# A change to a kernel

A Trainium2 kernel in Tile. Each change is traced through the code before it is run; then its result is given, and at the end why.

## The inputs

From the reference program:

~~~python
D_MODEL = 2048
BATCH = 1
SEQ = 256
DEPTH = 1
ATTN_HEADS = 8
HEAD_DIM = 128
ATTN_WIDTH = ATTN_HEADS * HEAD_DIM
REC_WIDTH = D_MODEL - ATTN_WIDTH
MIX_WIDTH = ATTN_WIDTH + REC_WIDTH
REC_BLOCKS = 8
REC_BLOCK = REC_WIDTH // REC_BLOCKS
CONV_WIDTH = 4
LRU_C = 8.0
IN_COLS = 3 * ATTN_WIDTH + 2 * REC_WIDTH
DILATED_PATTERNS = ((128, 1), (512, 4), (2048, 16))
ROPE_THETA = 10000.0
NEG_INF = -1e30
PEER_HEADS = 8
PEER_NKEYS = 128
PEER_EXPERTS = PEER_NKEYS * PEER_NKEYS
PEER_QDIM = 256
PEER_HALF = PEER_QDIM // 2
PEER_TOPK = 16
PEER_CHUNK = 128
DN_ALPHA = (2.0 * DEPTH) ** 0.25
DN_BETA = (8.0 * DEPTH) ** -0.25
LN_EPS = 1e-5
kernel_name = 'hymba_rglru_dilated_attn_peer'
_first_inputs = setup_inputs
_narrow_inputs = setup_inputs
~~~

The reference program's inputs, by name, type and shape:

~~~text
x: float32 [1, 256, 2048]
positions: int32 [1, 256]
w_in: float32 [1, 2048, 5120]
conv_w: float32 [1, 4, 1024]
conv_b: float32 [1, 1024]
rg_w_a: float32 [1, 8, 128, 128]
rg_b_a: float32 [1, 1024]
rg_w_x: float32 [1, 8, 128, 128]
rg_b_x: float32 [1, 1024]
lru_lambda: float32 [1, 1024]
gn_attn: float32 [1, 1024]
gn_rec: float32 [1, 1024]
w_out: float32 [1, 2048, 2048]
ln1_g: float32 [1, 2048]
ln1_b: float32 [1, 2048]
peer_wq: float32 [1, 2048, 2048]
peer_keys1: float32 [1, 128, 128]
peer_keys2: float32 [1, 128, 128]
peer_u: float32 [1, 16384, 2048]
peer_v: float32 [1, 16384, 2048]
ln2_g: float32 [1, 2048]
ln2_b: float32 [1, 2048]
~~~

## The kernel

This version passes the check below. Parts that the changes do not touch are left out, as marked.

~~~python
import math
from contextlib import ExitStack
import numpy as np
import concourse.bass as bass
import concourse.tile as tile
from concourse import mybir
from concourse._compat import with_exitstack
F32 = mybir.dt.float32
F32R = mybir.dt.float32r
F16 = mybir.dt.float16
I32 = mybir.dt.int32
U32 = mybir.dt.uint32
AF = mybir.ActivationFunctionType
ALU = mybir.AluOpType
AX = mybir.AxisListType
PSUM = bass.MemoryType.PSUM
P = 128
D = 2048
ND = D // P
T = 256
NT = T // P
H = 8
HD = 128
KTOP = 16
NK = 128
ALPHA = 2.0 ** 0.25
EPS = 1e-5
EPS_SCALED = EPS / math.sqrt(2.0)
MASK = -1e30
LOWEST = -3.0e38
CAND = [(a, b) for a in range(KTOP) for b in range(KTOP) if (a + 1) * (b + 1) <= KTOP]
NCAND = len(CAND)
CSEG = []
for _a in range(5):
    CSEG.append((sum((KTOP // (i + 1)) for i in range(_a)), _a, 1, KTOP // (_a + 1)))
CSEG.append((CSEG[-1][0] + CSEG[-1][3], 5, 3, 2))
CSEG.append((CSEG[-1][0] + 6, 8, 8, 1))
V_CONVW, V_CONVB, V_BA, V_BX, V_LAM, V_GNA, V_GNR, V_G1, V_B1 = 0, 32, 40, 48, 56, 64, 72, 80, 96
NVEC = 112
TWO_PI = 2.0 * math.pi
TURN_SCALE = float(np.nextafter(np.float32(TWO_PI), np.float32(0)))
PIECE_LOG = (20, 9, -2)
RND = 1.5 * 2.0 ** 23
GATE_SCALE = 2.0 ** 15
D0 = 48
LISTS = {"A": (0, D0, 28, 9, 38), "B": (D0, NK, 45, 16, 62)}
WQ_EVERY, WQ_TICK = 4, 2.0
U_EVERY, U_TICK, C_TICK, MIX_SPAN, M_EVERY, F_EVERY = 1000, 3.6, 2.6, 1.0, 1, 2
L_EVERY, L_TICK, M_TICK = 1000, 0.7, 1.0
PRE, HOTS, ROWS = 0, 4, 5
RAWS, HIS, LOS = 4, 4, 3
SEND_RATE, SEND_RATE_1 = 0.8, 0.25
def _turn_parts(scale):
    f = (scale / TWO_PI) % 1.0
    if f > 0.5:
        f -= 1.0
    hi = round(f * 2.0 ** 12) / 2.0 ** 12
    mid = round((f - hi) * 2.0 ** 24) / 2.0 ** 24
    lo = f - hi - mid
    return hi, mid, lo
@with_exitstack
def hybrid_layer_kernel(ctx: ExitStack, tc: tile.TileContext, t):
    nc = tc.nc
    dve, act, pool, pe = nc.vector, nc.scalar, nc.gpsimd, nc.tensor
    const = ctx.enter_context(tc.tile_pool(name="const", bufs=1))
    big = ctx.enter_context(tc.tile_pool(name="big", bufs=1))
    stream = ctx.enter_context(tc.tile_pool(name="stream", bufs=3))
    psum = ctx.enter_context(tc.tile_pool(name="psum", bufs=8, space=PSUM))
    dram = ctx.enter_context(tc.tile_pool(name="dram", bufs=1, space=bass.MemoryType.DRAM))
    def bank(name):
        return psum.tile([P, 512], F32, tag="ps", name=name)
    sides = []
    def side(gen, rate=None):
        sides.append([gen, 0.0, rate])
    def tick(n=1.0):
        for s in list(sides):
            s[1] += n if s[2] is None else s[2]
            while s[1] > 0:
                c = next(s[0], None)
                if c is None:
                    sides.remove(s)
                    break
                s[1] -= c
    def flush():
        while sides:
            tick()
    def load(src):
        raw = stream.tile([P, 1024], F32, tag="raw", name="raw", bufs=RAWS)
        nc.sync.dma_start(raw, src)
        return raw
    def weights(src, eng=None):
        return split(load(src), eng)
    def split(raw, eng=None):
        hi = stream.tile([P, 1024], F32R, tag="hi", name="hi", bufs=HIS)
        lo = stream.tile([P, 1024], F32R, tag="lo", name="lo", bufs=LOS)
        act.copy(hi, raw)
        (eng or dve).tensor_sub(lo, raw, hi.bitcast(F32))
        return hi, lo
    def mm3(out, ah, al, bh, bl, start, stop):
        pe.matmul(out, ah, bh, start=start, stop=False)
        pe.matmul(out, al, bh, start=False, stop=False)
        pe.matmul(out, ah, bl, start=False, stop=stop)
    xhl = big.tile([P, ND, 2, T], F32R, tag="act", name="xhl")
    def load_x(u):
        raw = load(t["xT"][u])
        hi = xhl[:, 4 * u:4 * u + 4, 0, :]
        r3 = raw.rearrange("p (d t) -> p d t", d=4)
        act.copy(hi, r3)
        dve.tensor_sub(xhl[:, 4 * u:4 * u + 4, 1, :], r3, hi.bitcast(F32))
    front = ExitStack()
    misc = front.enter_context(tc.tile_pool(name="misc", bufs=1))
    small = front.enter_context(tc.tile_pool(name="small", bufs=2))
    fr = front.enter_context(tc.tile_pool(name="front", bufs=1))
    def f8(shape, name, dt=F32):
        return fr.tile(shape, dt, tag="f8", name=name, bufs=11)
    ident = const.tile([P, P], F32, name="ident")
    identr = const.tile([P, P], F32R, name="identr")
    vec = const.tile([P, NVEC], F32, name="vec")
    keysT = const.tile([P, 2, NK], F32, name="keysT")
    iota = const.tile([P, NK], F32, name="iota")
    pidx = const.tile([P, 1], F32, name="pidx")
    mult_c = misc.tile([P, 384], F32, name="mult_c")
    bias_c = misc.tile([P, 384], F32, name="bias_c")
    pos_i = misc.tile([P, NT], I32, name="pos_i")
    freq = misc.tile([P, 64], F32, name="freq")
    rope = misc.tile([P, 2, NT, 2, 2, 64], F32, name="rope")
    def setup():
        pool.memset(ident, 1.0)
        pool.affine_select(ident, ident, pattern=[[-1, P]], compare_op=ALU.is_equal, fill=0.0, base=0,
                           channel_multiplier=1)
        pool.tensor_copy(identr, ident)
        pool.iota(iota, pattern=[[1, NK]], base=0, channel_multiplier=0, allow_small_or_imprecise_dtypes=True)
        pool.iota(pidx, pattern=[[0, 1]], base=0, channel_multiplier=1, allow_small_or_imprecise_dtypes=True)
        nc.sync.dma_start(pos_i, t["positions"])
        nc.sync.dma_start(freq, t["freq"].partition_broadcast(P))
# ... lines 136 to 140 left out
        pos_f = misc.tile([P, NT], F32, name="pos_f")
        dve.tensor_copy(pos_f, pos_i)
        RW = [P, NT, 64]
        ang, acc, piece, tr, rd, fine = (misc.tile(RW, F32, name=n) for n in
# ... lines 145 to 147 left out
        def wrap(x):
            dve.tensor_scalar(rd, x, RND, RND, op0=ALU.add, op1=ALU.subtract)
            dve.tensor_sub(x, x, rd)
        for j, lg in enumerate(PIECE_LOG):
            hi, mid, lo = _turn_parts(2.0 ** lg)
            m = RND * 2.0 ** lg
            inv = 2.0 ** -lg
            dve.tensor_scalar(piece, ang, m, m, op0=ALU.add, op1=ALU.subtract)
            dve.tensor_sub(ang, ang, piece)
            dst = acc if j == 0 else tr
            dve.tensor_scalar(dst, piece, hi * inv, None, op0=ALU.mult)
            wrap(dst)
# ... lines 160 to 177 left out
    def rsqrt(dst, src, scale, eps, post, pl, tag):
        w = list(src.shape)
        y = pl.tile(w, F32, tag=tag + "y", name="rs_y", bufs=1)
        q = pl.tile(w, F32, tag=tag + "q", name="rs_q", bufs=1)
        dve.tensor_scalar(y, src, scale, eps, op0=ALU.mult, op1=ALU.add)
        act.activation(q, y, AF.Sqrt, bias=0.0, scale=1.0)
        dve.reciprocal(dst, q)
        dve.tensor_tensor(q, dst, dst, op=ALU.mult)
        dve.tensor_tensor(q, q, y, op=ALU.mult)
        dve.tensor_scalar(q, q, -0.5 * post, 1.5 * post, op0=ALU.mult, op1=ALU.add)
        dve.tensor_tensor(dst, dst, q, op=ALU.mult)
# ... lines 189 to 192 left out
        ps = [bank(f"{name}{i}") for i in range(NT)]
# ... lines 194 to 205 left out
    def rotate(ps, which, half):
        dst = f8([P, 4, T], f"{'qk'[which]}T{half}")
        qkT[which, half] = dst
        rot = []
        for i in range(NT):
            src = ps[i].rearrange("p (h d) -> p h d", h=4)
            A = small.tile([P, 4, HD], F32, tag="ropeA", name="ropeA")
            B = small.tile([P, 4, HD], F32, tag="ropeB", name="ropeB", bufs=1)
# ... lines 214 to 228 left out
    PART = ((0, 128), (128, 384))
    def attend(half, ps):
# ... lines 231 to 236 left out
        for pair in range(2):
# ... lines 238 to 245 left out
            for h in hs:
                sc = scs[h]
                s = small.tile([P, 384], F32, tag="s", name="s")
                mx = small.tile([P, NT], F32, tag="mx", name="mx")
                p = small.tile([P, 384], F32, tag="p", name="p")
                den = small.tile([P, NT], F32, tag="den", name="den")
# ... lines 252 to 254 left out
                nmx = small.tile([P, NT], F32, tag="nmx", name="nmx")
# ... lines 256 to 268 left out
            for h in hs:
# ... lines 270 to 272 left out
                pT[h] = small.tile([P, 384], F32, tag="pT", name="pT")
# ... lines 274 to 287 left out
    def attn_mix():
        ssq = misc.tile([P, NT], F32, name="ssq")
        ra = misc.tile([P, NT], F32, name="ra")
# ... lines 291 to 301 left out
        for i in range(NT):
            for q in range(2):
# ... lines 304 to 306 left out
                raw = small.tile([P, 4, P], F32, tag="ropeA", name="mraw")
# ... lines 308 to 313 left out
    sp2 = const.tile([P, 8], F32, name="sp2")
    sp4 = const.tile([P, 8], F32, name="sp4")
    hb = const.tile([P, 16], F32, name="hb")
    ones = const.tile([P, P], F32, name="ones")
    def decay():
        lam = vec[:, V_LAM:V_LAM + 8]
        e1, e2, e3 = (misc.tile([P, 8], F32, name=n) for n in ("e1", "e2", "e3"))
# ... lines 321 to 323 left out
        act.activation(e1, e1, AF.Tanh, bias=0.0, scale=1.0 / 32.0)
# ... lines 325 to 344 left out
    def pair(ps, wh, wl, sl, m, dt):
        if dt:
            pe.matmul(ps[:, 0:T], wl[:, sl], m[:, dt, 0, :], start=False, stop=False)
        pe.matmul(ps, wh[:, sl], m[:, dt].rearrange("p a t -> p (a t)"), start=dt == 0, stop=dt == ND - 1)
        if not dt:
            pe.matmul(ps[:, 0:T], wl[:, sl], m[:, dt, 0, :], start=False, stop=False)
    def fold(dst, ps, pl):
        tmp = pl.tile([P, T], F32, tag="fold", name="fold")
        act.copy(tmp, ps[:, T:2 * T])
        dve.tensor_tensor(dst, ps[:, 0:T], tmp, op=ALU.add)
    wg = f8([P, 2, 8, P], "wg")
    rg = {}
    def inputs_of(n, ps):
        xr = small.tile([P, T], F32, tag="xr", name="xr")
# ... lines 359 to 367 left out
        gp = bank("gp")
# ... lines 369 to 378 left out
        nt = small.tile([P, T], F32, tag="xr", name="nt")
# ... lines 380 to 393 left out
    def gate_of(n, ps):
        ge, rec, sqp = rg["ge"], rg["rec"], rg["sqp"]
        fold(ge[:, n, :], ps, small)
        act.activation(ge[:, n, :], ge[:, n, :], AF.Gelu_apprx_tanh, bias=0.0, scale=1.0)
        yield 1
        dve.tensor_tensor(rec[:, n, :], rec[:, n, :], ge[:, n, :], op=ALU.mult)
        act.activation(sqp[:, n, :], rec[:, n, :], AF.Square, bias=0.0, scale=1.0)
        yield 1
        if n == 7:
            yield from rec_mix()
    mixR = []
    def rec_mix():
# ... lines 406 to 409 left out
        rr = misc.tile([P, T], F32, name="rr")
        rsqrt(rr, ssp[:, 0:T], 1.0 / (H * HD), EPS, 1.0 / ALPHA, small, "rr")
        yield 1
        for n in range(8):
            dve.scalar_tensor_tensor(rec[:, n, :], rec[:, n, :], vec[:, V_GNR + n:V_GNR + n + 1], rr,
                                     op0=ALU.mult, op1=ALU.mult)
            act.copy(mixR[0][:, n, :], rec[:, n, :])
            dve.tensor_sub(mixR[1][:, n, :], rec[:, n, :], mixR[0][:, n, :].bitcast(F32))
            if n % 2:
                yield 1
    side(setup())
    def recur(ns):
        for n in ns:
            ps = bank("rec")
            for q in range(2):
                wh, wl = weights(t["w_rec"][n, q])
                for j in range(8):
                    pair(ps, wh, wl, slice(j * P, (j + 1) * P), xhl, 8 * q + j)
                tick()
            side(inputs_of(n, ps) if n < 8 else gate_of(n - 8, ps))
    for half in range(2):
        for which in range(2):
            ps = project(3 * half + which, "qk"[which])
            side(rotate(ps, which, half))
            if half == 0 and which == 1:
                nc.sync.dma_start(wg, t["w_gate"])
                side(decay())
        ps = project(3 * half + 2, "v")
        if half:
            def both(ps=ps):
                yield from attend(1, ps)
                yield from attn_mix()
            side(both())
        else:
            side(attend(0, ps))
            for k in ("xc", "tA", "tI", "dd", "rec"):
                rg[k] = f8([P, 8, T], k)
        recur(range(4 * half, 4 * half + 4))
    for k in ("ge", "sqp"):
        rg[k] = f8([P, 8, T], k)
# ... lines 450 to 452 left out
    st = misc.tile([P, NT, 4, 6], F32, name="st")
    zp = {}
    def project_out(nch, part):
        if part == 0:
            zp[nch] = [bank(f"z{i}") for i in range(NT)]
        mix = mixA if part == 0 else mixR
        for g in range(4):
            wh, wl = weights(t["w_out"][nch, 4 * part + g])
            for i in range(NT):
                for j in range(2):
                    k = 2 * g + j
                    mm3(zp[nch][i], mix[0][:, k, i * P:(i + 1) * P], mix[1][:, k, i * P:(i + 1) * P],
                        wh[:, j * 512:(j + 1) * 512], wl[:, j * 512:(j + 1) * 512],
                        start=part == 0 and k == 0, stop=part == 1 and k == 7)
            tick()
        if part == 0:
            for i in range(NT):
                for j in range(4):
                    for hl in range(2):
                        pe.matmul(zp[nch][i][:, j * P:(j + 1) * P], xhl[:, 4 * nch + j, hl, i * P:(i + 1) * P],
                                  identr, start=False, stop=False)
    def evac_out(nch):
        for i in range(NT):
            dve.bn_stats(st[:, i, nch, :], zp[nch][i])
            act.copy(z[i][:, nch * 512:(nch + 1) * 512], zp[nch][i])
    project_out(0, 0)
    project_out(1, 0)
# ... lines 480 to 485 left out
    hT = big.tile([P, ND, 2, T], F32R, tag="act", name="hT")
    cf = []
    for i in range(NT):
        mv = small.tile([P, 2], F32, tag=f"mv{i}", name="mv")
        dve.bn_aggr(mv, st[:, i].rearrange("p a b -> p (a b)"))
        rs = small.tile([P, 1], F32, tag=f"rs{i}", name="rs")
        rsqrt(rs, mv[:, 1:2], 1.0, EPS_SCALED, 1.0, small, f"ln{i}")
        cf.append((mv[:, 0:1], rs))
    for q in range(4):
        for i in range(NT):
            sl = slice(q * 512, (q + 1) * 512)
            dve.tensor_scalar(z[i][:, sl], z[i][:, sl], cf[i][0], cf[i][1], op0=ALU.subtract, op1=ALU.mult)
            tp = bank("ztp")
            for j in range(4):
                pe.transpose(tp[:, j * P:(j + 1) * P], z[i][:, (4 * q + j) * P:(4 * q + j + 1) * P], ident)
            raw = small.tile([P, 4, P], F32, tag="ropeA", name="hraw")
            for j in range(4):
                dt = 4 * q + j
                act.activation(raw[:, j, :], tp[:, j * P:(j + 1) * P], AF.Identity,
                               bias=vec[:, V_B1 + dt:V_B1 + dt + 1], scale=vec[:, V_G1 + dt:V_G1 + dt + 1])
            hi = hT[:, 4 * q:4 * q + 4, 0, i * P:(i + 1) * P]
            dve.tensor_copy(hi, raw)
            dve.tensor_sub(hT[:, 4 * q:4 * q + 4, 1, i * P:(i + 1) * P], raw, hi.bitcast(F32))
    front.close()
    rt = ctx.enter_context(tc.tile_pool(name="route", bufs=1))
    gather = ctx.enter_context(tc.tile_pool(name="gather", bufs=ROWS))
    low = ExitStack()
    gpool = low.enter_context(tc.tile_pool(name="gpool", bufs=1))
    Gs = gpool.tile([P, NK, P], F32, name="Gs")
    Gd = dram.tile([NK, P, T], F32, name="Gd")
    scratch = Gs.rearrange("p a b -> p (a b)")
    sco = scratch[:, 0:16 * T].rearrange("p (r t) -> p r t", r=16)
    ex = scratch[:, 16 * T:16 * T + 6 * P].rearrange("p (i c h k) -> p i c h k", i=NT, c=3, h=H)
    slot = rt.tile([P, 2, T], F16, name="slot")
    gate = rt.tile([P, 2, T], F16, name="gate")
    irep = rt.tile([P, NK, 4], F16, name="irep")
    iotab = rt.tile([P, NK], F16, name="iotab")
    upper = rt.tile([P, NK], F32, name="upper")
    pick = rt.tile([P, 4, P], F16, name="pick")
    quarter = rt.tile([P, 1], F32, name="quarter")
    def tables():
        pool.iota(irep, pattern=[[1, NK], [0, 4]], base=0, channel_multiplier=0,
                  allow_small_or_imprecise_dtypes=True)
        pool.tensor_copy(iotab, iota)
        pool.affine_select(upper, ones, pattern=[[1, NK]], compare_op=ALU.is_gt, fill=0.0, base=0,
                           channel_multiplier=-1)
        dve.tensor_scalar(quarter, pidx, 1.0 / 32.0, -15.5 / 32.0, op0=ALU.mult, op1=ALU.add)
        dve.tensor_scalar(quarter, quarter, RND, RND, op0=ALU.add, op1=ALU.subtract)
        m32 = rt.tile([P, 4, 32], F32, tag="qf", name="m32")
        pool.iota(m32, pattern=[[0, 4], [1, 32]], base=0, channel_multiplier=0,
                  allow_small_or_imprecise_dtypes=True)
        for b in range(4):
            dve.tensor_scalar(pick[:, b, :], m32.rearrange("p a b -> p (a b)"), 32.0 * b, pidx, op0=ALU.add,
                              op1=ALU.is_equal)
        yield 1.5
    def top16(vals, idx, s):
        dve.max(vals[:, 0:8], s)
        dve.max_index(idx[:, 0:8], vals[:, 0:8], s)
        dve.match_replace(s, vals[:, 0:8], s, LOWEST)
        dve.max(vals[:, 8:16], s)
        dve.max_index(idx[:, 8:16], vals[:, 8:16], s)
    def scores(gq, ps):
        r0 = 4 * gq
        for j in range(4):
            qf = rt.tile([P, T], F32, tag="qf", name="qf")
            fold(qf, ps[j], rt)
            yield 0.4
            if j % 2 == 0:
                sc = bank("ks")
            for i in range(NT):
                c0 = (2 * (j % 2) + i) * NK
                pe.matmul(sc[:, c0:c0 + NK], qf[:, i * P:(i + 1) * P], keysT[:, j % 2, :], start=True, stop=True)
            if j % 2:
                act.copy(sco[:, r0 + j - 1:r0 + j + 1, :], sc.rearrange("p (j k) -> p j k", j=2))
        ready.add(gq)
    def choose(gq):
        r0 = 4 * gq
        G4 = NT * 2
        vals = rt.tile([P, G4, 2, KTOP], F32, tag="vals", name="vals")
        idx = rt.tile([P, G4, 2, KTOP], U32, tag="idx", name="idx")
        for i in range(NT):
            for j in range(4):
                g4, f = 2 * i + j // 2, j % 2
                top16(vals[:, g4, f], idx[:, g4, f], sco[:, r0 + j, i * P:(i + 1) * P])
                yield 0.65
        idf = rt.tile([P, G4, 2, KTOP], F32, tag="idf", name="idf")
        dve.tensor_copy(idf, idx)
        dve.tensor_scalar(idf[:, :, 0, :], idf[:, :, 0, :], float(NK), None, op0=ALU.mult)
        cs = rt.tile([P, G4, NCAND], F32, tag="cs", name="cs")
        ce = rt.tile([P, G4, NCAND], F32, tag="ce", name="ce")
        for dst, src in ((cs, vals), (ce, idf)):
            for off, a0, na, nb in CSEG:
                dve.tensor_tensor(dst[:, :, off:off + na * nb].rearrange("p h (a b) -> p h a b", a=na),
                                  src[:, :, 0, a0:a0 + na].unsqueeze(3).to_broadcast([P, G4, na, nb]),
                                  src[:, :, 1, 0:nb].unsqueeze(2).to_broadcast([P, G4, na, nb]), op=ALU.add)
            yield 1.0
        top = rt.tile([P, G4, KTOP], F32, tag="top", name="top")
        pos = rt.tile([P, G4, KTOP], U32, tag="idx", name="pos")
        for g4 in range(G4):
            top16(top[:, g4], pos[:, g4], cs[:, g4])
            yield 0.55
        pf = rt.tile([P, G4, KTOP], F32, tag="vals", name="pf")
        dve.tensor_copy(pf, pos)
        gt = rt.tile([P, G4, KTOP], F32, tag="gt", name="gt")
        dve.tensor_tensor(gt, top, top[:, :, 0:1].to_broadcast([P, G4, KTOP]), op=ALU.subtract)
        act.activation(gt, gt, AF.Exp, bias=0.0, scale=1.0)
        eid = rt.tile([P, G4, KTOP], F32, tag="idf", name="eid")
        for g4 in range(G4):
            for s8 in range(0, KTOP, 4):
                shp = [P, 4, NCAND]
                eq = rt.tile(shp, F32, tag="eq", name="eq", bufs=2)
                dve.tensor_tensor(eq, iota[:, 0:NCAND].unsqueeze(1).to_broadcast(shp),
                                  pf[:, g4, s8:s8 + 4].unsqueeze(2).to_broadcast(shp), op=ALU.is_equal)
                dve.tensor_tensor(eq, eq, ce[:, g4, :].unsqueeze(1).to_broadcast(shp), op=ALU.mult)
                yield 0.55
                dve.tensor_reduce(eid[:, g4, s8:s8 + 4], eq, axis=AX.X, op=ALU.add)
                yield 0.28
        den = rt.tile([P, G4], F32, tag="gden", name="gden")
        dve.tensor_reduce(den, gt, axis=AX.X, op=ALU.add)
        dve.tensor_scalar(den, den, ALPHA / GATE_SCALE, None, op0=ALU.mult)
        dve.reciprocal(den, den)
        for i in range(NT):
            hs = slice(2 * gq, 2 * gq + 2)
            g2 = slice(2 * i, 2 * i + 2)
            dve.tensor_tensor(ex[:, i, 2, hs], gt[:, g2], den[:, g2].unsqueeze(2).to_broadcast([P, 2, KTOP]),
                              op=ALU.mult)
            dve.tensor_scalar(ex[:, i, 0, hs], eid[:, g2], 1.0 / NK, -63.5 / NK, op0=ALU.mult, op1=ALU.add)
            dve.tensor_scalar(ex[:, i, 0, hs], ex[:, i, 0, hs], RND, RND, op0=ALU.add, op1=ALU.subtract)
            dve.scalar_tensor_tensor(ex[:, i, 1, hs], ex[:, i, 0, hs], -float(NK), eid[:, g2],
                                     op0=ALU.mult, op1=ALU.add)
        yield 1.5
    def slots():
        for i in range(NT):
            tp = bank("stp")
            for c in range(3):
                pe.transpose(tp[:, c * P:(c + 1) * P], ex[:, i, c].rearrange("p h k -> p (h k)"), ident)
            sl = slice(i * P, (i + 1) * P)
            act.copy(slot[:, :, sl], tp[:, 0:256].rearrange("p (a t) -> p a t", a=2))
            rest = rt.tile([P, P], F32, tag="qf", name="rest")
            act.copy(gate[:, 0, sl], tp[:, 256:384])
            dve.tensor_sub(rest, tp[:, 256:384], gate[:, 0, sl])
            act.copy(gate[:, 1, sl], rest)
        yield 1.5
    G_SHAPE = [P, NK, 4]
    done = set()
    def across(x):
        return x.unsqueeze(1).to_broadcast(G_SHAPE)
    def spread(half, count, gates):
        wait = []
        def finish():
            t0, oa, ob, parts = wait.pop(0)
            if gates:
                gp = bank("gp2")
            for j in range(4):
                if gates:
                    for x in range(2):
                        pe.matmul(gp[:, j * NK:(j + 1) * NK], ob[:, :, j], parts[x][:, :, j], start=x == 0,
                                  stop=x == 1)
                if count:
                    pe.matmul(cnt["ps"][:, half * NK:(half + 1) * NK], ob[:, :, j], oa[:, :, j],
                              start=t0 + j == 0, stop=t0 + j == P - 1)
            if gates:
                act.activation(Gs[:, :, t0:t0 + 4].rearrange("p i t -> p t i"),
                               gp.rearrange("p (t i) -> p t i", t=4), AF.Copy, bias=0.0, scale=1.0 / GATE_SCALE)
        for t0 in range(0, P, 4):
            sl = slice(half * P + t0, half * P + t0 + 4)
            oa = rt.tile(G_SHAPE, F16, tag="ta", name="oa", bufs=HOTS)
            ob = rt.tile(G_SHAPE, F16, tag="tb", name="ob", bufs=HOTS)
            dve.tensor_tensor(oa, irep, across(slot[:, 0, sl]), op=ALU.is_equal)
            dve.tensor_tensor(ob, irep, across(slot[:, 1, sl]), op=ALU.is_equal)
            if len(wait) > HOTS - 2:
                finish()
            yield 0.7
            parts = []
            for x in range(2 if gates else 0):
                pt = rt.tile(G_SHAPE, F16, tag=f"tp{x}", name=f"part{x}", bufs=HOTS)
                dve.tensor_tensor(pt, oa, across(gate[:, x, sl]), op=ALU.mult)
                parts.append(pt)
            wait.append((t0, oa, ob, parts))
            if gates:
                yield 0.7
        while wait:
            finish()
            yield 0.7
    def send(half):
        for c in range(0, NK, 8):
            tc.keep_in_program_order(act.dma_start(
                Gd[c:c + 8, :, half * P:(half + 1) * P].rearrange("i p t -> p i t"), Gs[:, c:c + 8, :]))
            yield 1.0
        done.add(("sent", half))
    lists = {}
    for which, (lo, hi, t0_end, t1_start, tiles) in LISTS.items():
        lists[which] = dict(lo=lo, hi=hi, t0_end=t0_end, t1_start=t1_start, tiles=tiles,
                            idx=const.tile([P, tiles], I32, name=f"lidx{which}"),
                            valid=const.tile([P, tiles], F32, name=f"valid{which}"))
    idx4 = const.tile([P, 4, lists["B"]["tiles"]], I32, name="idx4")
    bad = const.tile([P, 8], F32, name="bad")
    flag = const.tile([P, 1], I32, name="flag")
    def listing(which):
        L = lists[which]
        lo, hi, TL = L["lo"], L["hi"], L["tiles"]
        C = hi - lo
        cls = rt.tile([P, 3, C], F32, tag="cls", name="cls")
        run = rt.tile([P, 3, C], F32, tag="run", name="run")
        pp = rt.tile([P, 2, C], F32, tag="pp", name="pp")
        dve.tensor_scalar(pp, cnt["ps"][:, 0:2 * NK].rearrange("p (a i) -> p a i", a=2)[:, :, lo:hi], 0.0, None,
                          op0=ALU.is_gt)
        dve.tensor_tensor(cls[:, 1], pp[:, 0], pp[:, 1], op=ALU.mult)
# ... lines 694 to 697 left out
        tot = rt.tile([P, 4], F32, tag="tot", name="tot")
        dve.memset(tot, 0.0)
        dve.tensor_copy(tot[:, 0:3], run[:, :, C - 1])
        yield 1.5
        bp = bank("base")
        pe.matmul(bp[:, 0:4], upper, tot, start=True, stop=True)
        pe.matmul(bp[:, 4:8], ones, tot, start=True, stop=True)
        base = rt.tile([P, 8], F32, tag="base", name="base")
        act.copy(base, bp[:, 0:8])
        na, nb, n_c = base[:, 4:5], base[:, 5:6], base[:, 6:7]
        dve.tensor_tensor(nb, na, nb, op=ALU.add)
# ... lines 709 to 722 left out
        atb = rt.tile([P, C], F16, tag="atb", name="atb")
        pkb = rt.tile([P, C], F16, tag="pkb", name="pkb")
# ... lines 725 to 728 left out
        yield 3.5
        lp = bank("list")
        wait = []
        def finish():
            c0, om, ok = wait.pop(0)
            for j in range(4):
                pe.matmul(lp[:, 0:2 * TL], om[:, :, j], ok[:, :, :, j].rearrange("p a k -> p (a k)"),
                          start=c0 + j == 0, stop=c0 + j == C - 1)
        for c0 in range(0, C, 4):
            sl = slice(c0, c0 + 4)
            shp = [P, TL, 4]
            om = rt.tile(G_SHAPE, F16, tag="ta", name="om", bufs=HOTS)
            eq = rt.tile(shp, F16, tag="tb", name="eqk", bufs=HOTS)
            ok = rt.tile([P, 2, TL, 4], F16, tag="tp0", name="ok", bufs=HOTS)
# ... lines 743 to 745 left out
            dve.tensor_scalar(ok[:, 1], eq, pidx, None, op0=ALU.mult)
            wait.append((c0, om, ok))
            if len(wait) > 1:
                finish()
            yield 1.0
        finish()
        yield 1.0
        lf = rt.tile([P, 2, TL], F32, tag="cls", name="lf")
        act.copy(lf, lp[:, 0:2 * TL].rearrange("p (a k) -> p a k", a=2))
        if which == "B":
            lfb = rt.tile([P, 2, TL], F16, tag="atb", name="lfb")
            dve.tensor_copy(lfb, lf)
            ip = bank("idx4")
            for b in range(4):
                pe.matmul(ip[:, 2 * b * TL:2 * (b + 1) * TL], pick[:, b, :], lfb.rearrange("p a k -> p (a k)"),
                          start=True, stop=True)
            q4 = rt.tile([P, 4, 2, TL], F32, tag="run", name="q4")
            act.copy(q4.rearrange("p b a k -> p (b a k)"), ip[:, 0:8 * TL])
            dve.scalar_tensor_tensor(q4[:, :, 0], q4[:, :, 0], float(NK), q4[:, :, 1], op0=ALU.mult, op1=ALU.add)
            dve.tensor_scalar(idx4, q4[:, :, 0], 4.0, quarter, op0=ALU.mult, op1=ALU.add)
        dve.scalar_tensor_tensor(lf[:, 0], lf[:, 0], float(NK), lf[:, 1], op0=ALU.mult, op1=ALU.add)
        dve.tensor_copy(L["idx"], lf[:, 0])
        yield 1.5
        done.add(which)
    def route():
        yield from tables()
        for gq in range(4):
            while gq not in ready:
                yield 2.6
            yield from choose(gq)
        yield from slots()
        cnt["ps"] = bank("count")
        done.add("chosen")
        yield from spread(0, True, True)
        side(send(0), SEND_RATE)
        yield from spread(1, True, False)
        yield from listing("B")
        yield from listing("A")
        while ("sent", 0) not in done:
            yield 2.6
        yield from spread(1, False, True)
        side(send(1), SEND_RATE_1)
        for c in range(1, 6):
            dve.tensor_tensor(bad[:, 0:1], bad[:, 0:1], bad[:, c:c + 1], op=ALU.max)
        dve.tensor_copy(flag, bad[:, 0:1])
        while ("sent", 1) not in done:
            yield 2.6
    cnt = {}
    ready = set()
    unit = 0
    def relief(every):
        nonlocal unit
        unit += 1
        return None if unit % every == 0 else pool
    side(route())
    for gq in range(4):
        ps = [bank(f"q{j}") for j in range(4)]
        for g in range(8):
            wh, wl = weights(t["wq"][gq, g], relief(WQ_EVERY))
            for d in range(2):
                for j in range(4):
                    pair(ps[j], wh, wl, slice(d * 512 + j * P, d * 512 + (j + 1) * P), hT, 2 * g + d)
            tick(WQ_TICK)
        side(scores(gq, ps))
    Ad = {"A": dram.tile([D0, P, T], F32, name="AdA"),
          "B": dram.tile([lists["B"]["tiles"], P, T], F32, name="AdB")}
    halves = [[i for i in range(NT) if (k < lists["B"]["t0_end"], k >= lists["B"]["t1_start"])[i]]
              for k in range(lists["B"]["tiles"])]
    def project_u(ps, wh, wl, q, hv):
        for j in range(8):
            sl = slice(j * P, (j + 1) * P)
            dt = 8 * q + j
            if len(hv) == 2:
                pe.matmul(ps[:, 0:T], wh[:, sl], hT[:, dt, 0, :], start=dt == 0, stop=False)
                pe.matmul(ps[:, 0:T], wh[:, sl], hT[:, dt, 1, :], start=False, stop=False)
                pe.matmul(ps[:, 0:T], wl[:, sl], hT[:, dt, 0, :], start=False, stop=dt == ND - 1)
            else:
                ts = slice(hv[0] * P, (hv[0] + 1) * P)
                if dt:
                    pe.matmul(ps[:, 0:P], wl[:, sl], hT[:, dt, 0, ts], start=False, stop=False)
                pe.matmul(ps[:, 0:T], wh[:, sl], hT[:, dt, :, ts], start=dt == 0, stop=dt == ND - 1)
                if not dt:
                    pe.matmul(ps[:, 0:P], wl[:, sl], hT[:, dt, 0, ts], start=False, stop=False)
    def activate(ps, dst, hv):
        av = rt.tile([P, T], F32, tag="av", name="av", bufs=3)
        if len(hv) == 2:
            act.activation(av, ps[:, 0:T], AF.Gelu_apprx_tanh, bias=0.0, scale=1.0)
            act.dma_start(dst, av)
        else:
            tmp = rt.tile([P, P], F32, tag="half", name="half", bufs=2)
            act.copy(tmp, ps[:, P:T])
            dve.tensor_tensor(tmp, ps[:, 0:P], tmp, op=ALU.add)
            act.activation(av[:, 0:P], tmp, AF.Gelu_apprx_tanh, bias=0.0, scale=1.0)
            act.dma_start(dst[:, hv[0] * P:(hv[0] + 1) * P], av[:, 0:P])
    def dense(k, every):
        ps = bank("u")
        for q in range(2):
            wh, wl = weights(t["u"][k, q], relief(every))
            project_u(ps, wh, wl, q, (0, 1))
            if "B" in done and len(todo) > 4 * len(order) - 4 * AHEAD:
                fetch(1)
            tick(M_TICK if "A" in done else U_TICK if "chosen" in done else C_TICK)
        activate(ps, Ad["A"][k], (0, 1))
    fetched = {}
    todo = []
    def fetch(n=1):
        while n and todo:
            k, b = todo.pop(0)
            if b == 0:
                fetched[k] = gather.tile([P, D], F32, tag="row", name="ug")
            pool.indirect_dma_start(out=fetched[k][:, b * 512:(b + 1) * 512], out_offset=None, in_=t["un"],
                                    in_offset=bass.IndirectOffsetOnAxis(ap=idx4[:, b, k:k + 1], axis=0))
            n -= 1
    def listed(k, n):
        ps = bank("u")
        src = fetched.pop(k).rearrange("p (b x j) -> p x b j", b=4, x=ND)
        for q in range(2):
            raw = stream.tile([P, 1024], F32, tag="raw", name="raw", bufs=RAWS)
            dve.transpose(raw.rearrange("p (x b j) -> p x b j", x=8, b=4), src[:, 8 * q:8 * q + 8])
            wh, wl = split(raw, pool if (2 * n + q) % L_EVERY == L_EVERY - 1 else None)
            project_u(ps, wh, wl, q, halves[k])
            fetch(2)
            tick(L_TICK)
        activate(ps, Ad["B"][k], halves[k])
    def spaced(a, b):
        return [x for _, _, x in sorted([((i + 0.5) / len(a), 0, x) for i, x in enumerate(a)] +
                                        [((i + 0.5) / len(b), 1, x) for i, x in enumerate(b)], key=lambda y: y[:2])]
    def by_class(t0_end, t1_start, tiles, a=1.0, b=1.0):
        keyed = [((k + 0.5) / t1_start * a, k) for k in range(t1_start)]
        keyed += [((k + 0.5) / (t0_end - t1_start) * b, t1_start + k) for k in range(t0_end - t1_start)]
        return keyed + [((k + 0.5) / (tiles - t0_end), t0_end + k) for k in range(tiles - t0_end)]
    b = lists["B"]
    single = [k for k in range(b["tiles"]) if len(halves[k]) == 1]
    whole = [k for k in range(b["tiles"]) if len(halves[k]) == 2]
    order = spaced(single, whole)
    todo += [(k, b) for k in order for b in range(4)]
    AHEAD = ROWS - 1
    k = 0
    while k < PRE or k < D0 and len(todo) > 4 * len(order) - 4 * AHEAD:
        dense(k, (F_EVERY if "B" in done else U_EVERY) if "chosen" in done else 1000)
        k += 1
    while "B" not in done:
        tick(U_TICK)
    fetch(max(0, 4 * AHEAD - (4 * len(order) - len(todo))))
    for n, j in enumerate(spaced(order, [("dense", x) for x in range(k, D0)])):
        if isinstance(j, tuple):
            dense(j[1], M_EVERY)
        else:
            listed(j, n)
    flush()
    low.close()
    vp = ctx.enter_context(tc.tile_pool(name="vp", bufs=1))
    identw = vp.tile([P, 4, P], F32R, name="identw")
# ... lines 899 to 909 left out
    fin = vp.tile([P, 4, D], F32, tag="fin", name="fin", bufs=1)
# ... lines 911 to 916 left out
    def users(which, k):
        L = lists[which]
        return [i for i in range(NT) if (k < L["t0_end"], k >= L["t1_start"])[i]]
# ... lines 920 to 922 left out
    st2 = rt.tile([P, NT, 4, 6], F32, name="st2")
    def settle(i):
        for j in range(4):
            dve.bn_stats(st2[:, i, j, :], yb[i][j])
            act.copy(fin[:, i, j * 512:(j + 1) * 512], yb[i][j])
    def finish(i, stats, y):
        mv = rt.tile([P, 2], F32, tag="mv2", name="mv2", bufs=2)
        dve.bn_aggr(mv, stats[:, i].rearrange("p a b -> p (a b)"))
        rs = rt.tile([P, 1], F32, tag="rs2", name="rs2", bufs=2)
        rsqrt(rs, mv[:, 1:2], 1.0, EPS_SCALED, 1.0, rt, "l2")
        for m in range(4):
            sl = slice(m * 512, (m + 1) * 512)
            dve.scalar_tensor_tensor(y[:, i, sl], y[:, i, sl], mv[:, 0:1], fin[:, 2, sl],
                                     op0=ALU.subtract, op1=ALU.mult)
            dve.scalar_tensor_tensor(y[:, i, sl], y[:, i, sl], rs, fin[:, 3, sl], op0=ALU.mult, op1=ALU.add)
            if m % 2:
                sl = slice((m - 1) * 512, (m + 1) * 512)
                nc.sync.dma_start(t["out"][i * P:(i + 1) * P, sl], y[:, i, sl])
    for n, (which, k) in enumerate(order):
        L = lists[which]
        use = users(which, k)
        cols = slice(use[0] * P, (use[-1] + 1) * P)
        vr = gather.tile([P, D], F32, tag="row", name="vr")
        off = bass.IndirectOffsetOnAxis(ap=L["idx"][:, k:k + 1], axis=0)
        pool.indirect_dma_start(out=vr, out_offset=None, in_=t["v"], in_offset=off)
        gr = vp.tile([P, T], F32, tag="gr", name="gr", bufs=3)
        pool.indirect_dma_start(out=gr, out_offset=None, in_=Grows, in_offset=off)
        ar = vp.tile([P, T], F32, tag="ar", name="ar", bufs=3)
# ... lines 951 to 954 left out
        wr = vp.tile([P, T], F32, tag="wr", name="wr", bufs=2)
        dve.scalar_tensor_tensor(wr[:, cols], gr[:, cols], L["valid"][:, k:k + 1], ar[:, cols], op0=ALU.mult,
                                 op1=ALU.mult)
        wh = vp.tile([P, T], F32R, tag="vwh", name="vwh", bufs=2)
        wl = vp.tile([P, T], F32R, tag="vwl", name="vwl", bufs=2)
# ... lines 960 to 973 left out
    with tc.If(need > 0):
# ... lines 975 to 986 left out
        with tc.For_i(0, NK, 1) as it:
# ... lines 988 to 991 left out
            wr = vp.tile([P, T], F32, tag="wr", name="dwr", bufs=2)
            act.activation(wr, ps[:, 0:T], AF.Gelu_apprx_tanh, bias=0.0, scale=1.0)
            gr = vp.tile([P, T], F32, tag="gr", name="dgr", bufs=3)
            nc.sync.dma_start(gr, Gd[bass.ds(it, 1)].rearrange("a p d -> (a p) d"))
            dve.tensor_tensor(wr, wr, gr, op=ALU.mult)
            vr = gather.tile([P, D], F32, tag="row", name="dvr")
# ... lines 998 to 1021 left out
    def cols512(a):
        n = a.shape[1] // 512
        return a.reshape(8, 2, P, n, 512).transpose(3, 0, 2, 1, 4).reshape(n, 8, P, 1024)
# ... lines 1025 to 1031 left out
    def cv(a):
        return a.reshape(-1, P).T
# ... lines 1034 to 1043 left out
def kernel(**inputs):
# ... lines 1045 to 1048 left out
    aps = {k: nc.dram_tensor(k, a.shape, mybir.dt.from_np(a.dtype), kind="ExternalInput").ap()
           for k, a in arrays.items()}
    aps["out"] = nc.dram_tensor("out", (T, D), F32, kind="ExternalOutput").ap()
# ... lines 1052 to 1057 left out
~~~

## The check

Each version is built for the chip and then run in the instruction-level simulator with its race detector on. The run must end, and the outputs must be finite and agree with the reference within bounds. A version can fail by a data race, a semaphore race, a deadlock, NaN or inf, wrong values, a read of memory that it has not written, or a refusal by the build. The simulator fills memory that was never written with NaN and refuses most reads of bytes that still belong to an earlier tile. Tile gives a tile its slot at its first write; tiles of one tag take their slots in the order in which the code first writes them, while other ready work may be reordered; a deadlock over slots is found when the kernel is built.

## Change 1, to the kernel above

~~~diff
--- before.py
+++ after.py
@@ -45,11 +45,13 @@
 D0 = 48
 LISTS = {"A": (0, D0, 28, 9, 38), "B": (D0, NK, 45, 16, 62)}
 WQ_EVERY, WQ_TICK = 4, 2.0
-U_EVERY, U_TICK, C_TICK, MIX_SPAN, M_EVERY, F_EVERY = 1000, 3.6, 2.6, 1.0, 1, 2
-L_EVERY, L_TICK, M_TICK = 1000, 0.7, 1.0
+U_EVERY, U_TICK, C_TICK, MIX_SPAN, M_EVERY, F_EVERY = 1000, 4.5, 2.6, 1.0, 1, 2
+L_EVERY, L_TICK, M_TICK = 1000, 0.5, 2.0
+STAGED = 80
+CHOICE = [(0, None), (1, None), (2, 0), (3, 0), (2, 1), (3, 1)]
 PRE, HOTS, ROWS = 0, 4, 5
 RAWS, HIS, LOS = 4, 4, 3
-SEND_RATE, SEND_RATE_1 = 0.8, 0.25
+SEND_RATE, SEND_RATE_1 = 1.2, 0.25
 def _turn_parts(scale):
     f = (scale / TWO_PI) % 1.0
     if f > 0.5:
@@ -513,9 +515,9 @@
     gpool = low.enter_context(tc.tile_pool(name="gpool", bufs=1))
     Gs = gpool.tile([P, NK, P], F32, name="Gs")
     Gd = dram.tile([NK, P, T], F32, name="Gd")
-    scratch = Gs.rearrange("p a b -> p (a b)")
-    sco = scratch[:, 0:16 * T].rearrange("p (r t) -> p r t", r=16)
-    ex = scratch[:, 16 * T:16 * T + 6 * P].rearrange("p (i c h k) -> p i c h k", i=NT, c=3, h=H)
+    sco = [gather.tile([P, 8, T], F32, tag="row", name=f"sco{x}") for x in range(2)]
+    ex = gather.tile([P, 8, T], F32, tag="row", name="ex")
+    ex = ex.rearrange("p a b -> p (a b)")[:, 0:6 * P].rearrange("p (i c h k) -> p i c h k", i=NT, c=3, h=H)
     slot = rt.tile([P, 2, T], F16, name="slot")
     gate = rt.tile([P, 2, T], F16, name="gate")
     irep = rt.tile([P, NK, 4], F16, name="irep")
@@ -545,7 +547,7 @@
         dve.max(vals[:, 8:16], s)
         dve.max_index(idx[:, 8:16], vals[:, 8:16], s)
     def scores(gq, ps):
-        r0 = 4 * gq
+        r0 = 4 * (gq % 2)
         for j in range(4):
             qf = rt.tile([P, T], F32, tag="qf", name="qf")
             fold(qf, ps[j], rt)
@@ -556,17 +558,18 @@
                 c0 = (2 * (j % 2) + i) * NK
                 pe.matmul(sc[:, c0:c0 + NK], qf[:, i * P:(i + 1) * P], keysT[:, j % 2, :], start=True, stop=True)
             if j % 2:
-                act.copy(sco[:, r0 + j - 1:r0 + j + 1, :], sc.rearrange("p (j k) -> p j k", j=2))
+                act.copy(sco[gq // 2][:, r0 + j - 1:r0 + j + 1, :], sc.rearrange("p (j k) -> p j k", j=2))
         ready.add(gq)
-    def choose(gq):
-        r0 = 4 * gq
-        G4 = NT * 2
+    def choose(gq, half=None):
+        r0 = 4 * (gq % 2)
+        tiles = range(NT) if half is None else [half]
+        G4 = len(tiles) * 2
         vals = rt.tile([P, G4, 2, KTOP], F32, tag="vals", name="vals")
         idx = rt.tile([P, G4, 2, KTOP], U32, tag="idx", name="idx")
-        for i in range(NT):
+        for n, i in enumerate(tiles):
             for j in range(4):
-                g4, f = 2 * i + j // 2, j % 2
-                top16(vals[:, g4, f], idx[:, g4, f], sco[:, r0 + j, i * P:(i + 1) * P])
+                g4, f = 2 * n + j // 2, j % 2
+                top16(vals[:, g4, f], idx[:, g4, f], sco[gq // 2][:, r0 + j, i * P:(i + 1) * P])
                 yield 0.65
         idf = rt.tile([P, G4, 2, KTOP], F32, tag="idf", name="idf")
         dve.tensor_copy(idf, idx)
@@ -578,7 +581,7 @@
                 dve.tensor_tensor(dst[:, :, off:off + na * nb].rearrange("p h (a b) -> p h a b", a=na),
                                   src[:, :, 0, a0:a0 + na].unsqueeze(3).to_broadcast([P, G4, na, nb]),
                                   src[:, :, 1, 0:nb].unsqueeze(2).to_broadcast([P, G4, na, nb]), op=ALU.add)
-            yield 1.0
+            yield 0.8
         top = rt.tile([P, G4, KTOP], F32, tag="top", name="top")
         pos = rt.tile([P, G4, KTOP], U32, tag="idx", name="pos")
         for g4 in range(G4):
@@ -604,69 +607,74 @@
         dve.tensor_reduce(den, gt, axis=AX.X, op=ALU.add)
         dve.tensor_scalar(den, den, ALPHA / GATE_SCALE, None, op0=ALU.mult)
         dve.reciprocal(den, den)
-        for i in range(NT):
+        for n, i in enumerate(tiles):
             hs = slice(2 * gq, 2 * gq + 2)
-            g2 = slice(2 * i, 2 * i + 2)
+            g2 = slice(2 * n, 2 * n + 2)
             dve.tensor_tensor(ex[:, i, 2, hs], gt[:, g2], den[:, g2].unsqueeze(2).to_broadcast([P, 2, KTOP]),
                               op=ALU.mult)
             dve.tensor_scalar(ex[:, i, 0, hs], eid[:, g2], 1.0 / NK, -63.5 / NK, op0=ALU.mult, op1=ALU.add)
             dve.tensor_scalar(ex[:, i, 0, hs], ex[:, i, 0, hs], RND, RND, op0=ALU.add, op1=ALU.subtract)
             dve.scalar_tensor_tensor(ex[:, i, 1, hs], ex[:, i, 0, hs], -float(NK), eid[:, g2],
                                      op0=ALU.mult, op1=ALU.add)
-        yield 1.5
-    def slots():
-        for i in range(NT):
-            tp = bank("stp")
-            for c in range(3):
-                pe.transpose(tp[:, c * P:(c + 1) * P], ex[:, i, c].rearrange("p h k -> p (h k)"), ident)
-            sl = slice(i * P, (i + 1) * P)
-            act.copy(slot[:, :, sl], tp[:, 0:256].rearrange("p (a t) -> p a t", a=2))
-            rest = rt.tile([P, P], F32, tag="qf", name="rest")
-            act.copy(gate[:, 0, sl], tp[:, 256:384])
-            dve.tensor_sub(rest, tp[:, 256:384], gate[:, 0, sl])
-            act.copy(gate[:, 1, sl], rest)
-        yield 1.5
+        yield 0.7 * len(tiles)
+    def slots(i):
+        tp = bank("stp")
+        for c in range(3):
+            pe.transpose(tp[:, c * P:(c + 1) * P], ex[:, i, c].rearrange("p h k -> p (h k)"), ident)
+        sl = slice(i * P, (i + 1) * P)
+        act.copy(slot[:, :, sl], tp[:, 0:256].rearrange("p (a t) -> p a t", a=2))
+        rest = rt.tile([P, P], F32, tag="qf", name="rest")
+        act.copy(gate[:, 0, sl], tp[:, 256:384])
+        dve.tensor_sub(rest, tp[:, 256:384], gate[:, 0, sl])
+        act.copy(gate[:, 1, sl], rest)
+        yield 0.8
     G_SHAPE = [P, NK, 4]
     done = set()
     def across(x):
         return x.unsqueeze(1).to_broadcast(G_SHAPE)
-    def spread(half, count, gates):
+    def spread(half, staged):
         wait = []
+        stage = []
         def finish():
             t0, oa, ob, parts = wait.pop(0)
-            if gates:
-                gp = bank("gp2")
+            gp = bank("gp2")
             for j in range(4):
-                if gates:
-                    for x in range(2):
-                        pe.matmul(gp[:, j * NK:(j + 1) * NK], ob[:, :, j], parts[x][:, :, j], start=x == 0,
-                                  stop=x == 1)
-                if count:
-                    pe.matmul(cnt["ps"][:, half * NK:(half + 1) * NK], ob[:, :, j], oa[:, :, j],
-                              start=t0 + j == 0, stop=t0 + j == P - 1)
-            if gates:
-                act.activation(Gs[:, :, t0:t0 + 4].rearrange("p i t -> p t i"),
-                               gp.rearrange("p (t i) -> p t i", t=4), AF.Copy, bias=0.0, scale=1.0 / GATE_SCALE)
+                for x in range(2):
+                    pe.matmul(gp[:, j * NK:(j + 1) * NK], ob[:, :, j], parts[x][:, :, j], start=x == 0, stop=x == 1)
+                pe.matmul(cnt["ps"][:, half * NK:(half + 1) * NK], ob[:, :, j], oa[:, :, j], start=t0 + j == 0,
+                          stop=t0 + j == P - 1)
+            if t0 < staged:
+                if t0 % 16 == 0:
+                    stage.append(gather.tile([P, NK, 16], F32, tag="row", name="stage"))
+                dst = stage[-1][:, :, t0 % 16:t0 % 16 + 4]
+            else:
+                dst = Gs[:, :, t0:t0 + 4]
+            act.activation(dst.rearrange("p i t -> p t i"), gp.rearrange("p (t i) -> p t i", t=4), AF.Copy, bias=0.0,
+                           scale=1.0 / GATE_SCALE)
         for t0 in range(0, P, 4):
             sl = slice(half * P + t0, half * P + t0 + 4)
             oa = rt.tile(G_SHAPE, F16, tag="ta", name="oa", bufs=HOTS)
             ob = rt.tile(G_SHAPE, F16, tag="tb", name="ob", bufs=HOTS)
+            if t0 == staged:
+                while staged and ("sent", 0) not in done:
+                    yield 2.6
             dve.tensor_tensor(oa, irep, across(slot[:, 0, sl]), op=ALU.is_equal)
             dve.tensor_tensor(ob, irep, across(slot[:, 1, sl]), op=ALU.is_equal)
             if len(wait) > HOTS - 2:
                 finish()
             yield 0.7
             parts = []
-            for x in range(2 if gates else 0):
+            for x in range(2):
                 pt = rt.tile(G_SHAPE, F16, tag=f"tp{x}", name=f"part{x}", bufs=HOTS)
                 dve.tensor_tensor(pt, oa, across(gate[:, x, sl]), op=ALU.mult)
                 parts.append(pt)
             wait.append((t0, oa, ob, parts))
-            if gates:
-                yield 0.7
+            yield 0.7
         while wait:
             finish()
             yield 0.7
+        for n, x in enumerate(stage):
+            act.copy(Gs[:, :, 16 * n:16 * n + 16], x)
     def send(half):
         for c in range(0, NK, 8):
             tc.keep_in_program_order(act.dma_start(
@@ -769,22 +777,21 @@
         done.add(which)
     def route():
         yield from tables()
-        for gq in range(4):
+        for gq, half in CHOICE:
             while gq not in ready:
                 yield 2.6
-            yield from choose(gq)
-        yield from slots()
-        cnt["ps"] = bank("count")
-        done.add("chosen")
-        yield from spread(0, True, True)
-        side(send(0), SEND_RATE)
-        yield from spread(1, True, False)
+            yield from choose(gq, half)
+            if half is not None and (gq, half) == max(x for x in CHOICE if x[1] == half):
+                yield from slots(half)
+                if half == 0:
+                    cnt["ps"] = bank("count")
+                    done.add("chosen")
+                    yield from spread(0, 0)
+                    side(send(0), SEND_RATE)
+        yield from spread(1, STAGED)
         yield from listing("B")
+        side(send(1), SEND_RATE_1)
         yield from listing("A")
-        while ("sent", 0) not in done:
-            yield 2.6
-        yield from spread(1, False, True)
-        side(send(1), SEND_RATE_1)
         for c in range(1, 6):
             dve.tensor_tensor(bad[:, 0:1], bad[:, 0:1], bad[:, c:c + 1], op=ALU.max)
         dve.tensor_copy(flag, bad[:, 0:1])
~~~

### Trace

1. The diff in order.
- Constants: `U_TICK`, `L_TICK`, `M_TICK` and `SEND_RATE` change; `STAGED = 80` and `CHOICE` are new.
- `sco` becomes two tiles and `ex` one tile of `gather` tag "row" (5 slots). They were views of `Gs`.
- `scores` and `choose`: row base `4 * (gq % 2)`, tile `sco[gq // 2]`. `choose` takes an optional half, so G4 is 4 or 2.
- `slots(i)` handles one half: bank `stp`, and columns of `slot` and `gate`.
- `spread(half, staged)` always does counts and gates. Early columns go to `stage` tiles (tag "row"), and copies into `Gs` come at the end.
- `route`: half 0 is spread and `side(send(0), SEND_RATE)` is called before the half-1 choices; `send(1)` starts between the two listings.

2. Sizes of tag "row". `[P, 8, T]` is 8*256*4 = 8192 bytes per partition, `[P, NK, 16]` is 128*16*4 = 8192, and `[P, D]` is 2048*4 = 8192. The slot size and the five slots stay as they were, so the pool does not grow. `ex` uses 6*128 = 768 of 2048 elements, and (i c h k) = 2*3*8*16 = 768 matches.

3. Indices of `sco`. gq=0 writes rows 0..3 of sco0, gq=1 rows 4..7, gq=2 rows 0..3 of sco1, gq=3 rows 4..7. The writer is `act.copy(sco[gq // 2][:, r0 + j - 1:r0 + j + 1, :], ...)` with j = 1 and 3, two rows of 256 each: all four rows are covered. The reader uses the same `gq // 2` and `r0 + j`. `ready.add(gq)` follows the last copy and `while gq not in ready` guards the read. Closed.

4. `choose` with a half. For (2, 1): `tiles = [1]`, G4 = 2, n=0, i=1. For j = 0..3, g4 = 0,0,1,1 and f = 0,1,0,1. The read columns are 128..255. `match_replace` changes only those columns, and each half of each row is consumed once, so (2, 0) leaves the data of (2, 1) intact. The output is `ex[:, 1, c, 4:6]` from `gt[:, 0:2]` and `eid[:, 0:2]`, shape [P, 2, 16] on both sides. `den[:, g2].unsqueeze(2).to_broadcast([P, 2, KTOP])` agrees. With `None`, n equals i and the old code returns. Tags `vals`, `idx` and `cs` keep their maximum size from the G4=4 calls. `pos` reuses tag `idx` only after `dve.tensor_copy(idf, idx)`, the last reader; `eid` takes `idf`'s slot after the `ce` adds. Neither order changes.

5. Is `ex` full when `slots` reads it? By `CHOICE`, half 0 gets heads 0..3 from gq 0 and 1, 4..5 from (2,0), 6..7 from (3,0). The maximum over half 0 is (3, 0), so `slots(0)` runs right after that. For half 1 the maximum is (3, 1), after (2, 1). Each transpose reads `ex[:, i, c]` with that i only. `gate` and `slot` columns of half 1 are written by `slots(1)` before `spread(1, STAGED)`. No unwritten bytes are read.

6. `spread(0, 0)`. At t0=0, `t0 == staged` holds but `while staged and ...` is false. `t0 < 0` is never true, so all 128 columns go straight to `Gs`; `stage` stays empty. The former users of `Gs` as scratch are gone, so a live `sco` or `ex` cannot be overwritten by these writes, though sco1 and `ex` are still needed for half 1. That was the one thing the early spread could have damaged, and the move to "row" closes it.

7. `spread(1, 80)`, by hand. Iterations 0, 4, 8 fill `wait`; at t0=12 three entries exceed HOTS - 2 = 2 and `finish` takes 0. It makes stage 0 and writes columns 0..3. Entry 16 makes stage 1, and so on up to entry 64, finished in iteration 76, which makes stage 4. At t0=80, `wait` holds 68, 72, 76. The generator yields until ("sent", 0), then finishes 68 into stage 4, columns 4..7. Entry 76 is finished at t0=88 and fills columns 12..15. Entry 80 is finished at t0=92 and is the first to write `Gs`. The last three come from the final `while wait`. Could `Gs` be overwritten before half 0 is sent? All 16 slices of `send(0)` have been traced before ("sent", 0) is added, so the column-80 write is later in code order and the tracked WAR dependency makes it wait for the DMAs. Five copies then fill columns 0..79, and direct writes gave 80..127: 128 in all.

8. Slots of "row". Before the stages, sco0, sco1 and `ex` take three. Their last readers are choose(1), choose(3,1) and `slots(1)`, all traced before stage 0. Stages 0 and 1 can take free slots, and 2..4 take those three. Does a fetched row intrude while five stages hold everything? `fetch` in `dense` needs `"B" in done`, and the later one follows `while "B" not in done`; B is added after `spread(1, STAGED)` ended with the copies out. So `ug` comes after the stages in first-write order and waits only for copies that need the half-0 DMAs. For their data those DMAs need only half-0 `Gs` writes. No cycle.

9. Generator progress. Can the wait at t0=80 spin for ever? `send(0)` is its own side with 1.2 per tick and 16 yields of 1.0. It advances on every `tick`, from `dense` or from `while "B" not in done: tick(U_TICK)`. It ends, so the wait ends. `send(1)` advances at 0.25 and `flush` would drain whatever is left of it. `oa` and `ob` are declared before the yield, but no other generator uses `ta` or `tb` in that gap.

10. PSUM. `count` is first written in `spread(0, 0)` and read up to `listing("A")`. Alongside are one `u` bank, `gp2` banks, `stp`, `base`, `list` and `idx4`. The `q` banks are drained because ready 3 precedes. Eight slots suffice, as each of the others is evacuated soon after being filled.
In the count bank half 0 ends (t0+j = 127, stop) before half 1 starts at columns 128..255. By the Trainium skill's PSUM page, a start clears bits of the bank but not data, so finished half-0 counts survive. In `gp`, each pair x=0,1 completes before the next j starts in the same bank; the count matmul in between targets another bank. Closed.

11. `send(1)` before `listing("A")`. Its source `Gs` is complete by step 7. `listing` reads `cnt["ps"]` and writes `rt` tiles, not `Gs`. `Gd` columns 128..255 differ from those of `send(0)`. `route` still ends only after ("sent", 1), and `low.close()` follows `flush()`. The removed wait for ("sent", 0) is replaced by the one inside `spread`.

12. Legality. The new `act.copy(Gs[:, :, 16n:16n+16], x)` is an SBUF-to-SBUF F32 copy of shape [P, 128, 16] on both sides. The `gp` activation reads PSUM and writes SBUF on ScalarE. No GpSimd operand moves to PSUM. `fetch` is unchanged; `idx4` is written in listing B before `done.add`.

13. Tick constants only shift when sides are traced. If dense tiles run out first (k = 48), `spaced` with an empty list iterates nothing and divides by nothing. `dense` writes `Ad` and, before `"B" in done` holds, shares no buffer with the stages.

14. Weighing: no fault was found. The riskiest new access is the half-1 write into `Gs` from column 80 on while half 0 leaves by DMA; `while staged and ("sent", 0) not in done` closes it, with the staged copies traced later still. The second risk, five stages on five slots, is closed by the `"B" in done` test. What remains is the scheduler's handling of slots and of `keep_in_program_order`, where the printed lines show no cycle. The forecast is a pass.

Verdict before the run: it passes the check (chance of passing: 87 in 100).

### Result

The version passed the check.

## Why change 1 passed

A near version produced NaN or inf:

~~~text
NonfiniteError: wr_14369 has 67 nonfinite elements, 0.2044677734375%
~~~

From that version to this one:

~~~diff
--- before.py
+++ after.py
@@ -46,11 +46,11 @@
 LISTS = {"A": (0, D0, 28, 9, 38), "B": (D0, NK, 45, 16, 62)}
 WQ_EVERY, WQ_TICK = 4, 2.0
-U_EVERY, U_TICK, C_TICK, MIX_SPAN, M_EVERY, F_EVERY = 1000, 3.6, 2.6, 1.0, 1, 2
+U_EVERY, U_TICK, C_TICK, MIX_SPAN, M_EVERY, F_EVERY = 1000, 4.5, 2.6, 1.0, 1, 2
 L_EVERY, L_TICK, M_TICK = 1000, 0.5, 2.0
-STAGED = 64
+STAGED = 80
 CHOICE = [(0, None), (1, None), (2, 0), (3, 0), (2, 1), (3, 1)]
 PRE, HOTS, ROWS = 0, 4, 5
 RAWS, HIS, LOS = 4, 4, 3
-SEND_RATE, SEND_RATE_1 = 0.8, 0.25
+SEND_RATE, SEND_RATE_1 = 1.2, 0.25
 def _turn_parts(scale):
     f = (scale / TWO_PI) % 1.0
@@ -516,7 +516,7 @@
     Gs = gpool.tile([P, NK, P], F32, name="Gs")
     Gd = dram.tile([NK, P, T], F32, name="Gd")
-    scratch = Gs.rearrange("p a b -> p (a b)")
-    sco = scratch[:, 0:16 * T].rearrange("p (r t) -> p r t", r=16)
-    ex = scratch[:, 16 * T:16 * T + 6 * P].rearrange("p (i c h k) -> p i c h k", i=NT, c=3, h=H)
+    sco = [gather.tile([P, 8, T], F32, tag="row", name=f"sco{x}") for x in range(2)]
+    ex = gather.tile([P, 8, T], F32, tag="row", name="ex")
+    ex = ex.rearrange("p a b -> p (a b)")[:, 0:6 * P].rearrange("p (i c h k) -> p i c h k", i=NT, c=3, h=H)
     slot = rt.tile([P, 2, T], F16, name="slot")
     gate = rt.tile([P, 2, T], F16, name="gate")
@@ -548,5 +548,5 @@
         dve.max_index(idx[:, 8:16], vals[:, 8:16], s)
     def scores(gq, ps):
-        r0 = 4 * gq
+        r0 = 4 * (gq % 2)
         for j in range(4):
             qf = rt.tile([P, T], F32, tag="qf", name="qf")
@@ -559,8 +559,8 @@
                 pe.matmul(sc[:, c0:c0 + NK], qf[:, i * P:(i + 1) * P], keysT[:, j % 2, :], start=True, stop=True)
             if j % 2:
-                act.copy(sco[:, r0 + j - 1:r0 + j + 1, :], sc.rearrange("p (j k) -> p j k", j=2))
+                act.copy(sco[gq // 2][:, r0 + j - 1:r0 + j + 1, :], sc.rearrange("p (j k) -> p j k", j=2))
         ready.add(gq)
     def choose(gq, half=None):
-        r0 = 4 * gq
+        r0 = 4 * (gq % 2)
         tiles = range(NT) if half is None else [half]
         G4 = len(tiles) * 2
@@ -570,5 +570,5 @@
             for j in range(4):
                 g4, f = 2 * n + j // 2, j % 2
-                top16(vals[:, g4, f], idx[:, g4, f], sco[:, r0 + j, i * P:(i + 1) * P])
+                top16(vals[:, g4, f], idx[:, g4, f], sco[gq // 2][:, r0 + j, i * P:(i + 1) * P])
                 yield 0.65
         idf = rt.tile([P, G4, 2, KTOP], F32, tag="idf", name="idf")
~~~

The change spreads and sends half 0 while `choose(2, 1)`, `choose(3, 1)` and `slots(1)` still need scores and `ex`. What keeps this right is `sco = [gather.tile(...)...]` and `ex = gather.tile(...)`: they no longer share bytes with `Gs`. The rule comes from the code: two overlapping views of one tile may not both hold live values.

In the near version `sco` was elements 0 to 4095 of `Gs` and `ex` 4096 to 4863. `spread(0, 0)` overwrote the half-1 scores and `ex` entries. Then `dve.match_replace(s, vals[:, 0:8], s, LOWEST)` put -3.0e38 into finished half-0 gates, at `i` = 17, 19, 21, 23 (gq 2) and 25 to 31 odd (gq 3), while `send(0)` was only starting. Ordered accesses raise no race.

The message names `wr`, the product of `gr`, `valid` and `ar`. Likely a sent -3.0e38 overflows wherever `ar` exceeds about 1.13; 67 of 128*256 = 32768 elements is 0.2045%, which fits a few hits. The message does not name that pair, and the constants differ too; no run isolates them. In the kernel before the change every `choose` and `slots` ended before the first `spread`, which protected the same views.

The trace in hindsight. The forecast was right. Step 6 decided it, by noting that the early spread can no longer overwrite a live `sco` or `ex`. Its words "the one thing the early spread could have damaged" hold for what the spread overwrites, but the step leaves out the other direction: with the old views `choose(2, 1)` and `choose(3, 1)` would also write `LOWEST` and new `ex` values into half-0 gates not yet sent. Step 14 ranks the column-80 write as riskiest and leaves the scratch move out. The counts in step 7 (entry 64 finished at 76, entry 80 at 92) recount correctly. The pass settles the step 14 doubt about slots and `keep_in_program_order` for the build and simulator only; a chip run is not run.

To carry over. When a change moves the filling or sending of a buffer ahead of later work, list every view carved from that buffer and check both directions: what the fill overwrites, and what the later work writes into it before it is sent.
